# Prompt attention pipelined per PSUM bank, with later-block sums precomputed on the Vector engine, and the final-norm squares issued one tile earlier

A Trainium2 kernel in raw Bass, reviewed for correctness before it was run.

## The reference

~~~python
import jax, jax.numpy as jnp
from jax import lax
import numpy as np
D_MODEL = 1024
BATCH = 1
SEQ = 512
DEPTH = 1
DEC_BATCH = 8
DEC_SEQ = 16
PAST_LEN = 512
CHUNK = 64
N_HEADS = 8
HEAD_DIM = 64
ATTN_WIDTH = N_HEADS * HEAD_DIM
CONV_WIDTH = 512
CONV_K = 3
Q_BLOCK = 128
N_GROUPS = 4
EXPERTS_PER_GROUP = 4
N_EXPERTS = N_GROUPS * EXPERTS_PER_GROUP
TOP_K = 2
D_EXPERT = 512
PLE_DIM = 256
EPS = 1e-6
IN_SIZES = (ATTN_WIDTH, ATTN_WIDTH, ATTN_WIDTH, CONV_WIDTH, CONV_WIDTH, CONV_WIDTH, D_MODEL, D_MODEL)
IN_TOTAL = sum(IN_SIZES)
kernel_name = "stickbreak_shortconv_hmoe_stream_step"
def rmsnorm(x, g):
    xf = x.astype(jnp.float32)
    y = xf * lax.rsqrt(jnp.mean(xf * xf, axis=-1, keepdims=True) + EPS) * g.astype(jnp.float32)
    return y.astype(x.dtype)
def mix_projections(x, ln_mix, w_in, q_norm, k_norm):
    h = rmsnorm(x, ln_mix)
    z = h @ w_in
    cuts = np.cumsum(IN_SIZES)[:-1].tolist()
    q, k, v, cb, cc, cx, ga, gb = jnp.split(z, cuts, axis=-1)
    hs = x.shape[:-1] + (N_HEADS, HEAD_DIM)
    q = rmsnorm(q.reshape(hs), q_norm)
    k = rmsnorm(k.reshape(hs), k_norm)
    v = v.reshape(hs)
    u = cc * cx
    return q, k, v, cb, u, ga, gb
def stick_breaking(q, k, v, q_pos, k_pos):
    z = jnp.einsum('bqhd,bkhd->bhqk', q.astype(jnp.float32), k.astype(jnp.float32)) * (HEAD_DIM ** -0.5)
    mask = k_pos[None, :] < q_pos[:, None]
    log_keep = jnp.where(mask, jax.nn.log_sigmoid(-z), 0.0)
    after = lax.cumsum(log_keep, axis=3, reverse=True) - log_keep
    a = jnp.where(mask, jnp.exp(jax.nn.log_sigmoid(z) + after), 0.0)
    return jnp.einsum('bhqk,bkhd->bqhd', a, v.astype(jnp.float32)).astype(v.dtype)
def stick_breaking_blocked(q, k, v):
    b, s = q.shape[0], q.shape[1]
    k_pos = jnp.arange(s)
    def one_block(i):
        qs = lax.dynamic_slice_in_dim(q, i * Q_BLOCK, Q_BLOCK, axis=1)
        return stick_breaking(qs, k, v, i * Q_BLOCK + jnp.arange(Q_BLOCK), k_pos)
    out = lax.map(one_block, jnp.arange(s // Q_BLOCK))
    return out.transpose(1, 0, 2, 3, 4).reshape(b, s, N_HEADS, HEAD_DIM)
def short_conv(u, u_past, conv_w):
    t = u.shape[1]
    ext = jnp.concatenate([u_past.astype(u.dtype), u], axis=1)
    y = sum(conv_w[j] * ext[:, j:j + t, :] for j in range(CONV_K))
    return y, ext[:, -(CONV_K - 1):, :]
def hier_moe(h, w_rg, b_rg, w_re, b_re, w_eg, w_eu, w_ed):
    lg = (h @ w_rg + b_rg).astype(jnp.float32)
    pg = jax.nn.softmax(lg, axis=-1)
    g_sel = jnp.argmax(lg, axis=-1)
    p_sel = jnp.max(pg, axis=-1)
    le = (h @ w_re + b_re).astype(jnp.float32).reshape(h.shape[:-1] + (N_GROUPS, EXPERTS_PER_GROUP))
    le_sel = jnp.take_along_axis(le, g_sel[..., None, None], axis=-2)[..., 0, :]
    vals, idx = lax.top_k(le_sel, TOP_K)
    w2 = jax.nn.softmax(vals, axis=-1)
    eidx = g_sel[..., None] * EXPERTS_PER_GROUP + idx
    gate = p_sel[..., None] * jnp.sum(jax.nn.one_hot(eidx, N_EXPERTS, dtype=jnp.float32) * w2[..., None], axis=-2)
    gate = gate.astype(h.dtype)
    out = jnp.zeros_like(h)
    for e in range(N_EXPERTS):
        y = (jax.nn.silu(h @ w_eg[e]) * (h @ w_eu[e])) @ w_ed[e]
        out = out + gate[..., e:e + 1] * y
    return out
def merge_and_channel(x, attn_out, cb, conv_y, ga, gb, p, lw):
    ya = attn_out.reshape(attn_out.shape[:-2] + (ATTN_WIDTH,)) @ lw['w_attn_branch']
    yb = (cb * conv_y) @ lw['w_conv_branch']
    m = jax.nn.sigmoid(ga) * ya + jax.nn.sigmoid(gb) * yb
    x = x + m @ lw['w_out']
    x = x + hier_moe(rmsnorm(x, lw['ln_ffn']), lw['w_router_group'], lw['b_router_group'],
                     lw['w_router_expert'], lw['b_router_expert'],
                     lw['w_exp_gate'], lw['w_exp_up'], lw['w_exp_down'])
    gate = jax.nn.sigmoid(rmsnorm(x, lw['ln_ple']) @ lw['w_ple_gate'])
    return x + gate * (p @ lw['w_ple_proj'])
def setup_inputs(seed: int = 0) -> dict:
    key = jax.random.key(seed)
    ks = jax.random.split(key, 32)
    def nrm(k, shape, scale=1.0):
        return jax.random.normal(k, shape, jnp.float32) * scale
    L = DEPTH
    return {
        'x_prompt': nrm(ks[0], (BATCH, SEQ, D_MODEL)),
        'x_sample': nrm(ks[1], (DEC_BATCH, DEC_SEQ, D_MODEL)),
        'cache_k': nrm(ks[2], (L, DEC_BATCH, PAST_LEN, N_HEADS, HEAD_DIM)),
        'cache_v': nrm(ks[3], (L, DEC_BATCH, PAST_LEN, N_HEADS, HEAD_DIM)),
        'state_conv': nrm(ks[4], (L, DEC_BATCH, CONV_K - 1, CONV_WIDTH)),
        'p_prompt': nrm(ks[5], (L, BATCH, SEQ, PLE_DIM)),
        'p_sample': nrm(ks[6], (L, DEC_BATCH, DEC_SEQ, PLE_DIM)),
        'ln_mix': 1.0 + nrm(ks[7], (L, D_MODEL), 0.05),
        'w_in': nrm(ks[8], (L, D_MODEL, IN_TOTAL), D_MODEL ** -0.5),
        'q_norm': 1.0 + nrm(ks[9], (L, HEAD_DIM), 0.05),
        'k_norm': 1.0 + nrm(ks[10], (L, HEAD_DIM), 0.05),
        'conv_w': nrm(ks[11], (L, CONV_K, CONV_WIDTH), CONV_K ** -0.5),
        'w_attn_branch': nrm(ks[12], (L, ATTN_WIDTH, D_MODEL), ATTN_WIDTH ** -0.5),
        'w_conv_branch': nrm(ks[13], (L, CONV_WIDTH, D_MODEL), CONV_WIDTH ** -0.5),
        'w_out': nrm(ks[14], (L, D_MODEL, D_MODEL), D_MODEL ** -0.5),
        'ln_ffn': 1.0 + nrm(ks[15], (L, D_MODEL), 0.05),
        'w_router_group': nrm(ks[16], (L, D_MODEL, N_GROUPS), D_MODEL ** -0.5),
        'b_router_group': nrm(ks[17], (L, N_GROUPS), 0.01),
        'w_router_expert': nrm(ks[18], (L, D_MODEL, N_EXPERTS), D_MODEL ** -0.5),
        'b_router_expert': nrm(ks[19], (L, N_EXPERTS), 0.01),
        'w_exp_gate': nrm(ks[20], (L, N_EXPERTS, D_MODEL, D_EXPERT), D_MODEL ** -0.5),
        'w_exp_up': nrm(ks[21], (L, N_EXPERTS, D_MODEL, D_EXPERT), D_MODEL ** -0.5),
        'w_exp_down': nrm(ks[22], (L, N_EXPERTS, D_EXPERT, D_MODEL), D_EXPERT ** -0.5),
        'ln_ple': 1.0 + nrm(ks[23], (L, D_MODEL), 0.05),
        'w_ple_gate': nrm(ks[24], (L, D_MODEL, D_MODEL), D_MODEL ** -0.5),
        'w_ple_proj': nrm(ks[25], (L, PLE_DIM, D_MODEL), PLE_DIM ** -0.5),
    }
def reference(x_prompt, x_sample, cache_k, cache_v, state_conv, p_prompt, p_sample,
              ln_mix, w_in, q_norm, k_norm, conv_w, w_attn_branch, w_conv_branch, w_out,
              ln_ffn, w_router_group, b_router_group, w_router_expert, b_router_expert,
              w_exp_gate, w_exp_up, w_exp_down, ln_ple, w_ple_gate, w_ple_proj):
    xp, xs = x_prompt, x_sample
    kp_l, vp_l, cp_l, ks_l, vs_l, cs_l = [], [], [], [], [], []
    for i in range(DEPTH):
        lw = dict(w_attn_branch=w_attn_branch[i], w_conv_branch=w_conv_branch[i], w_out=w_out[i],
                  ln_ffn=ln_ffn[i], w_router_group=w_router_group[i], b_router_group=b_router_group[i],
                  w_router_expert=w_router_expert[i], b_router_expert=b_router_expert[i],
                  w_exp_gate=w_exp_gate[i], w_exp_up=w_exp_up[i], w_exp_down=w_exp_down[i],
                  ln_ple=ln_ple[i], w_ple_gate=w_ple_gate[i], w_ple_proj=w_ple_proj[i])
        q, k, v, cb, u, ga, gb = mix_projections(xp, ln_mix[i], w_in[i], q_norm[i], k_norm[i])
        attn = stick_breaking_blocked(q, k, v)
        u0 = jnp.zeros((u.shape[0], CONV_K - 1, CONV_WIDTH), u.dtype)
        conv_y, conv_new = short_conv(u, u0, conv_w[i])
        xp = merge_and_channel(xp, attn, cb, conv_y, ga, gb, p_prompt[i], lw)
        kp_l.append(k); vp_l.append(v); cp_l.append(conv_new)
        q, k, v, cb, u, ga, gb = mix_projections(xs, ln_mix[i], w_in[i], q_norm[i], k_norm[i])
        past = cache_k.shape[2]
        t = xs.shape[1]
        k_all = jnp.concatenate([cache_k[i].astype(k.dtype), k], axis=1)
        v_all = jnp.concatenate([cache_v[i].astype(v.dtype), v], axis=1)
        attn = stick_breaking(q, k_all, v_all, past + jnp.arange(t), jnp.arange(past + t))
        conv_y, conv_new = short_conv(u, state_conv[i], conv_w[i])
        xs = merge_and_channel(xs, attn, cb, conv_y, ga, gb, p_sample[i], lw)
        ks_l.append(k); vs_l.append(v); cs_l.append(conv_new)
    new_k_prompt = jnp.stack(kp_l)
    new_v_prompt = jnp.stack(vp_l)
    new_conv_prompt = jnp.stack(cp_l)
    new_k_sample = jnp.stack(ks_l)
    new_v_sample = jnp.stack(vs_l)
    new_conv_sample = jnp.stack(cs_l)
    return (xp, xs, new_k_prompt, new_v_prompt, new_conv_prompt, new_k_sample, new_v_sample, new_conv_sample)
_drawn_inputs = setup_inputs
def setup_inputs(seed=0):
    import zlib
    import numpy as np
    out = dict(_drawn_inputs(seed))
    spreads = {}
    factors = {'q_norm': 4.24, 'b_router_group': 11.064, 'b_router_expert': 5.901, 'ln_ple': 7.294}
    for name, (base, spread) in spreads.items():
        noise = np.random.default_rng([zlib.crc32(name.encode()), seed]).standard_normal(out[name].shape)
        drawn = base * np.exp(spread * noise) if base else spread * noise
        out[name] = __import__('jax').numpy.asarray(drawn.astype(out[name].dtype))
    for name, factor in factors.items():
        out[name] = (out[name] * factor).astype(out[name].dtype)
    return out
~~~

## The kernel before

This version passed the check below.

Parts that the change does not touch are left out, as marked.

~~~python
from contextlib import ExitStack
import numpy as np
import concourse.bass as bass
from concourse import mybir
F32, F32R, BF16, I32 = mybir.dt.float32, mybir.dt.float32r, mybir.dt.bfloat16, mybir.dt.int32
ACT, ALU, AX = mybir.ActivationFunctionType, mybir.AluOpType, mybir.AxisListType
P = 128
D = 1024
KD = D // P
TP, B, TS = 512, 8, 16
T = TP + B * TS
NT = T // P
W = 512
KW = W // P
H, HD = 8, 64
HP = H // 2
PAST = 512
KB = PAST // P
NG, EG = 4, 4
NE = NG * EG
FE = 512
PLE = 256
EPS = 1e-6
C = 128
OV_TILES = (T - C) // P
RING = 4
HALF = T // 2
NB = 2 * KD
U_CC = 3 * KD // 2
U_C = U_CC + 3 * KW
U_D = U_C + 2 * NB
U_P, U_M = U_D + KD, U_D + KD + 2
F_CC = 3 * NT
F_D = F_CC + 3 * 2 * KW
F_P, F_G = F_D + 2 * NT, F_D + 4 * NT
NSTREAM = 12
U_G = U_M + NE * NSTREAM
G_X, G_STATE, G_QK, G_CONV, G_PLE, G_R, G_F = 0, 10, 11, 21, 22, 27, 37
# ... lines 39 to 66 left out
def program(nc, I, O):
    ctx = ExitStack()
    with ctx:
        base = 16512
        cursor = [base]
        def at(name, shape, dt, off):
            return nc.alloc_sbuf_tensor_at(name, shape, dt, offset=off)
        def size(shape, dt=F32):
# ... lines 75 to 101 left out
        mhalf = sb("mhalf", [P, 8])
        lnb_off = cursor[0]
        lnb = sb("lnb", [P, D])
        qkg = sb("qkg", [P, 2, HD])
# ... lines 106 to 145 left out
        XR = Region(NT * D * 4)
        HT = Region(2 * KD * T * 4)
        CT = Region(2 * KW * T * 4)
        AT = Region(2 * KW * T * 4)
        QK = Region(2 * KW * T * 4)
        VV = Region(NT * W * 4)
        TAIL = Region(229344 - cursor[0])
        x = XR.lay(("x", [P, NT, D], F32))
        hh, hl = HT.lay(("hh", [P, KD, T], F32R), ("hl", [P, KD, T], F32R))
        ch, cl = CT.lay(("ch", [P, KW, T], F32R), ("cl", [P, KW, T], F32R))
        ah, al = AT.lay(("ah", [P, KW, T], F32R), ("al", [P, KW, T], F32R))
        qT, kT = QK.lay(("qT", [P, KW, T], F32), ("kT", [P, KW, T], F32))
        v = VV.lay(("v", [P, NT, W], F32))
        hn, zb, sqb, qn1, qn2 = AT.lay(("hn", [P, 2, D], F32), ("zb", [P, 2, W], F32), ("sqb", [P, 1, W], F32),
                                       ("qn1", [P, 1, W], F32), ("qn2", [P, 2, W], F32))
        junk = TAIL.lay(("junk", [P, D], F32))
        ccT, yc = XR.lay(("ccT", [P, KW, T], F32), ("yc", [P, KW, T], F32))
        up, us = TAIL.lay(("up", [P, KW, 2 + TP], F32), ("us", [P, KW, B, 2 + TS], F32))
        ncv = at("ncv", [2 + 2 * B, W], F32, AT.start)
        st = at("st", [2 * B, W], F32, VV.start)
        tm0, tm1, sp0, sp1 = XR.lay(("tm0", [P, 1280], F32), ("tm1", [P, 1280], F32),
                                    ("sp0", [P, 1280], F32), ("sp1", [P, 1280], F32))
        a0, a1 = TAIL.lay(("a0", [P, 1280], F32), ("a1", [P, 1280], F32))
        tmp1280, sp1280, a1280 = [tm0, tm1], [sp0, sp1], [a0, a1]
        vc, tms, sps, spl = XR.lay(("vc", [P, KB, W], F32), ("tms", [P, W], F32), ("sps", [P, W], F32),
                                   ("spl", [P, KB - 1, P], F32))
        kc, sg = TAIL.lay(("kc", [P, KB, W], F32), ("sg", [P, T], F32))
        ktc, qs, ks, a_s = VV.lay(("ktc", [P, 2, HP, P], F32), ("qs", [P, HP, P], F32), ("ks", [P, HP, P], F32),
                                  ("a_s", [P, W], F32))
        vn = at("vn", [TS, W], F32, lnb_off)
        m = QK.lay(("m", [P, KD, T], F32))
        mt = TAIL.lay(("mt", [P, T], F32))
        h2 = QK.lay(("h2", [P, NT, D], F32))
        h2T = at("h2T", [P, KD, T], F32, VV.start)
        praw, junk2 = CT.lay(("praw", [P, NT, PLE], F32), ("junk2", [P, D], F32))
        ph, pl = [at(n, [P, 2, T], F32R, CT.start + KW * T * 4 + i * 2 * T * 4) for i, n in enumerate(("ph", "pl"))]
        pp = AT.lay(("pp", [P, NT, D], F32))
        xe, xh, xl, si, hm, mh, ml, y = HT.lay(
            ("xe", [P, 2, D], F32), ("xh", [P, KD, P], F32R), ("xl", [P, KD, P], F32R), ("si", [P, FE], F32),
            ("hm", [P, FE], F32), ("mh", [P, FE // P, P], F32R), ("ml", [P, FE // P, P], F32R), ("y", [P, 2, D], F32))
# ... lines 186 to 190 left out
        NYG = 4
        yg = at("yg", [P, NYG, D], F32, VV.start)
        hn3, eo, junk3 = QK.lay(("hn3", [P, 2, D], F32), ("eo", [P, 4, W], F32), ("junk3", [P, D], F32))
        bank = [ctx.enter_context(nc.psum_tensor(f"bank{i}", [P, 512], F32)) for i in range(8)]
        Xd = nc.dram_tensor("moe_rows", ((NE * C) + NE * OV_TILES * P, D), F32, kind="Internal").ap()
        Yd = nc.dram_tensor("moe_out", ((NE * C) + NE * OV_TILES * P, D), F32, kind="Internal").ap()
        def sem(name):
            return ctx.enter_context(nc.semaphore(name))
# ... lines 199 to 227 left out
        s_zero = sem("rows_zeroed")
        s_z = sem("scores")
        s_ln1 = sem("log_terms")
        s_spr = sem("softplus")
        s_sp = sem("softplus_masked")
        s_acc = sem("log_sums")
        s_ea = sem("weights_exp")
        s_am = sem("weights_masked")
        s_av = sem("head_pairs_summed")
        s_ah = sem("attn_hi")
        s_al = sem("attn_lo")
        s_kc = [sem(f"cache_k_loaded{i}") for i in range(2)]
        s_vcl = sem("cache_v_loaded")
        s_qb = sem("queries_placed")
        s_qs = sem("sample_rows_moved")
        s_kt = sem("cache_k_transposed")
        s_kta = sem("cache_kT_scalar")
        s_ktv = sem("cache_kT_vector")
        s_zs = sem("sample_scores")
        s_lns = sem("sample_log_terms")
        s_sps = sem("sample_softplus")
        s_spn = sem("sample_softplus_masked")
        s_spl = sem("later_blocks_summed")
        s_accs = sem("sample_log_sums")
        s_eas = sem("sample_weights_exp")
        s_ams = sem("sample_weights_masked")
        s_avs = sem("sample_values")
        s_af = sem("sample_attn_kept")
        s_gate = sem("gate_sigmoids")
        s_br = sem("branches_gated")
        s_m = sem("merged")
        s_mh = sem("merged_hi")
        s_ml = sem("merged_lo")
        s_xr = sem("x_reloaded")
        s_ple = sem("ple_rows_loaded")
        s_rt = sem("router_logits")
        s_rx = sem("router_exps")
        s_d = sem("router_differences")
# ... lines 266 to 290 left out
        s_yg = [sem(f"outputs_gathered{i}") for i in range(NYG)]
        s_yu = sem("outputs_added")
        s_eo = sem("result_tile")
        s_out = [sem(f"result_stored{i}") for i in range(4)]
# ... lines 295 to 307 left out
        def part(slot, short):
            return slot[:, 0] if short else slot
        def split_hi(act, u, short=False):
            act.wait_ge(s_raw[u.raw], u.loaded())
            if u.c >= RING:
                act.wait_ge(s_mm, u.mm(RING))
            nc.scalar.activation(part(whi[:, u.slot], short), part(raws[u.raw], short), ACT.Copy).then_inc(s_hi, 1)
        def split_lo(dve, u, short=False):
            dve.wait_ge(s_hi, u.count())
            nc.vector.tensor_tensor(out=part(wlo[:, u.slot], short), in0=part(raws[u.raw], short),
                                    in1=part(whi[:, u.slot], short).bitcast(F32), op=ALU.subtract).then_inc(s_lo, 1)
        def gate_unit(c):
            return Unit(U_C + 2 * c) if isinstance(c, int) else Unit(U_C + 2 * c[1], 4, c[0])
        def number(c):
            return c if isinstance(c, int) else 2 * c[0] + c[1]
        def later(c, n):
            return c + n if isinstance(c, int) else (c[0], c[1] + n)
        def is_zero(n):
            return isinstance(n, int) and n == 0
        def half_rows(h):
            return slice(h * HALF, (h + 1) * HALF)
        def three(pe, out, a_hi, a_lo, b_hi, b_lo, first, last):
            pe.matmul(out, a_hi, b_hi, start=first, stop=False, skip_group_check=True)
            pe.matmul(out, a_lo, b_hi, start=False, stop=False, skip_group_check=True)
            return pe.matmul(out, a_hi, b_lo, start=False, stop=last, skip_group_check=True)
        def ring_bank(g):
            return bank[7 - 2 * (g % 2)] if G_R <= g < G_F else bank[5 + g % 3]
        def tile_done(u0, t, by_tile):
            if by_tile:
                return 5 * u0 + t + 1 if t < NT - 1 else 5 * (u0 + 4)
            return 5 * (u0 + 3) + t + 1
        def rows(w, k0, col):
            return w[k0 * P:(k0 + 2) * P, col:col + W].rearrange("(k p) c -> p k c", p=P)
        def flat(name):
            return I[name].rearrange("o k n -> (o k) n")
        @block.sync
        def _(sp):
# ... lines 345 to 353 left out
            for c in range(1, 3):
                for i in range(4):
                    load_unit(sp, Unit(4 * c + i), rows(w_in, 2 * i, W * c))
            for c, place in enumerate((4, 5, 3)):
                for j in range(KW):
                    load_columns(sp, Unit(U_CC + KW * c + j), w_in, KW * place + j)
# ... lines 360 to 492 left out
        def _(pool):
# ... lines 494 to 504 left out
            pl_.affine_select(out=ident[:], in_=ident[:], compare_op=ALU.not_equal, fill=1.0, base=0,
                              pattern=[[-1, P]], channel_multiplier=1).then_inc(s_made, 1)
            pl_.affine_select(out=um[:], in_=um[:], compare_op=ALU.is_ge, fill=0.0, base=0,
                              pattern=[[-1, P]], channel_multiplier=1).then_inc(s_made, 1)
            pl_.affine_select(out=before[:], in_=before[:], compare_op=ALU.is_gt, fill=0.0, base=0,
# ... lines 510 to 518 left out
            def row_rms(i):
                pool.wait_ge(s_sq, i + 1)
                link(pl_.tensor_scalar(rms[:, i:i + 1], ss[:, i:i + 1], 1.0 / D, EPS, ALU.mult, ALU.add))
                pl_.tensor_tensor(rr[:, i:i + 1], rms[:, i:i + 1], mhalf[:, 0:1], ALU.pow).then_inc(s_r, 1)
            for t in range(NT):
# ... lines 524 to 534 left out
            for n in range(2 * NT):
# ... lines 536 to 550 left out
                pool.wait_ge(s_ssq, n + 1)
                link(pl_.tensor_scalar(msq[:, n], ssq[:, n], 1.0 / HD, EPS, ALU.mult, ALU.add))
                pl_.tensor_tensor(rq[:, n], msq[:, n], mhalf[:, :], ALU.pow).then_inc(s_rq, 1)
                if n > NT:
                    store_k(n - 1)
            store_k(2 * NT - 1)
            for t in range(NT):
                pool.wait_ge(s_free, 2 * NT + t + 1)
                pool.dma_start(vp[:, t] if t < NT - 1 else vs, v[:, t]).then_inc(s_vout, 16)
            with pool.Fori(0, NE) as e:
                pool.dma_start(Xd[bass.ds(e * C, C), :].rearrange("r (a b) -> r a b", b=P),
                               zero[:, None, :].to_broadcast([P, D // P, P])).then_inc(s_zero, 16)
            pool.wait_ge(s_free, F_CC + 4 * KW)
            pl_.tensor_copy(cpk[:, :, 0:2], up[:, :, TP:TP + 2]).then_inc(s_cpk, 1)
            for j in range(KW):
                pl_.tensor_copy(cpk[:, j, 2:].rearrange("p (b s) -> p b s", s=2), us[:, j, :, TS:TS + 2]).then_inc(s_cpk, 1)
            pool.wait_ge(s_trf, G_CONV + 1)
            pool.dma_start(O[4].rearrange("o b j c -> (o b j) c"), ncv[0:2]).then_inc(s_ncvo, 16)
            pool.dma_start(O[7].rearrange("o b j c -> (o b j) c"), ncv[2:]).then_inc(s_ncvo, 16)
            diag = (0, 512, 1024, 896)
            for h in range(H + 1):
                if h < H:
                    pool.wait_ge(s_spr, 3 * h + 3)
                    for i in range(4):
                        blk = sp1280[h % 2][:, diag[i]:diag[i] + P]
                        pl_.affine_select(out=blk, in_=blk, compare_op=ALU.is_gt, fill=0.0, base=0,
                                          pattern=[[1, P]], channel_multiplier=-1).then_inc(s_sp, 1)
                if h > 0:
                    pool.wait_ge(s_ea, 3 * h)
                    for i in range(4):
                        blk = a1280[(h - 1) % 2][:, diag[i]:diag[i] + P]
                        pl_.affine_select(out=blk, in_=blk, compare_op=ALU.is_gt, fill=0.0, base=0,
                                          pattern=[[1, P]], channel_multiplier=-1).then_inc(s_am, 1)
            def mask_softplus(b):
                pool.wait_ge(s_sps, 2 * b + 2)
                pl_.affine_select(out=spn_rows[0:TS], in_=spn_rows[0:TS], compare_op=ALU.is_gt, fill=0.0, base=0,
                                  pattern=[[0, H], [1, TS]], channel_multiplier=-1).then_inc(s_spn, 1)
            def mask_weights(b):
                pool.wait_ge(s_eas, 2 * b + 2)
                pl_.affine_select(out=an[:, :], in_=an[:, :], compare_op=ALU.is_gt, fill=0.0, base=0,
                                  pattern=[[0, H], [1, TS]], channel_multiplier=-1).then_inc(s_ams, 1)
            mask_softplus(0)
            for b in range(1, B):
                mask_weights(b - 1)
                mask_softplus(b)
            mask_weights(B - 1)
# ... lines 597 to 617 left out
            with pool.If(over > 0):
                pl_.tensor_tensor(free_[0:1], ones1[0:1], ones1[0:1], ALU.add).then_inc(s_o_free, 1)
                with pool.Fori(0, NE * OV_TILES) as o:
                    pool.wait_ge(s_o_act, 3 * o + 6)
                    pool.dma_start(Yd[bass.ds(NE * C + o * P, P), :], y[:, 0]).then_inc(s_o_st, 16)
                    pool.wait_ge(s_o_st, 16 * o + 16)
                    pl_.tensor_tensor(free_[0:1], ones1[0:1], ones1[0:1], ALU.add).then_inc(s_o_free, 1)
            pool.wait_ge(s_yo[0], 16 * NE // 2)
            pool.wait_ge(s_yo[1], 16 * NE // 2)
            def gather(i, n_rows):
                if i >= 2 * NT:
                    return
                if i >= NYG:
                    pool.wait_ge(s_yu, i - NYG + 1)
                pool.indirect_dma_start(out=yg[:, i % NYG, :], out_offset=None, in_=Yd[0:n_rows, :],
                                        in_offset=bass.IndirectOffsetOnAxis(ap=slot[:, i % 2, i // 2:i // 2 + 1], axis=0)
# ... lines 634 to 648 left out
        def _(act):
            sc = nc.scalar
            hi = lambda u: split_hi(act, Unit(u))
            def square(i, out, wait_sem, value):
                act.wait_ge(wait_sem, value)
                if i % NT:
# ... lines 655 to 673 left out
            def x_square(t):
                square(t, junk, s_x[t], 16)
            x_square(0)
            hi(0)
# ... lines 678 to 706 left out
                    act.wait_ge(s_mm, Unit(U_CC + j).half(h))
                    sc.activation(ccT[:, j, half_rows(h)], bank[2 * (j % 2) + h][:, 0:HALF], ACT.Copy).then_inc(s_free, 1)
                hi(U_CC + KW + j)
            for j in range(KW):
                hi(U_CC + 2 * KW + j)
            for j in range(KW):
                split_hi(act, Unit(U_C + j), j % 2 == 1)
                act.wait_ge(s_free, F_CC + 4 * KW + 2 * j + 2)
                sc.activation(ch[:, j], ccT[:, j], ACT.Copy).then_inc(s_ch, 1)
            act.wait_ge(s_cl, KW)
            act.wait_ge(s_cpk, 1 + KW)
            act.wait_ge(s_ncvo, 32)
            for h in range(H + 1):
                if h < H:
                    tmp, zb3 = tmp1280[h % 2], bank[3 * (h % 2):3 * (h % 2) + 3]
                    act.wait_ge(s_z, h + 1)
                    if h >= 2:
                        act.wait_ge(s_spr, 3 * (h - 1))
                    for i, width in enumerate((512, 512, 256)):
                        sc.activation(tmp[:, 512 * i:512 * i + width], zb3[i][:, 0:width], ACT.Abs).then_inc(s_ln1, 1)
                    act.wait_ge(s_ln1, 5 * h + 3)
                    sc.activation(tmp[:, :], tmp[:, :], ACT.Exp, scale=-1.0).then_inc(s_ln1, 1)
                    act.wait_ge(s_ln1, 5 * h + 4)
                    sc.activation(tmp[:, :], tmp[:, :], ACT.Ln, bias=1.0).then_inc(s_ln1, 1)
                if h > 0:
                    a, zb3 = a1280[(h - 1) % 2], bank[3 * ((h - 1) % 2):3 * ((h - 1) % 2) + 3]
                    act.wait_ge(s_acc, h)
                    if h >= 3:
                        act.wait_ge(s_av, h - 2)
                    for i, width in enumerate((512, 512, 256)):
                        sc.activation(a[:, 512 * i:512 * i + width], zb3[i][:, 0:width], ACT.Exp).then_inc(s_ea, 1)
                if h in (3, 5, 7):
                    pair = (h - 3) // 2
                    act.wait_ge(s_av, 2 * pair + 2)
                    sc.activation(ah[:, pair, 0:TP], bank[6 + pair % 2][:, :], ACT.Copy).then_inc(s_ah, 1)
            act.wait_ge(s_av, H)
            sc.activation(ah[:, HP - 1, 0:TP], bank[6 + (HP - 1) % 2][:, :], ACT.Copy).then_inc(s_ah, 1)
            def keys_out(b, i):
                act.wait_ge(s_kt, 4 * b + 2 * i + 1)
                if not (is_zero(b) and i == 0):
                    act.wait_ge(s_zs, 2 * b + i)
                sc.activation(ktc[:, 0], bank[0][:, :].rearrange("p (h t) -> p h t", h=HP), ACT.Copy).then_inc(s_kta, 1)
            def logs(b, par):
                zs, zn = bank[2 + par][:, :], small[par][0:TS, 0:P]
                act.wait_ge(s_zs, 2 * b + 2)
# ... lines 752 to 755 left out
                act.wait_ge(s_lns, 6 * b + 2)
                sc.activation(tms[:], tms[:], ACT.Exp, scale=-1.0).then_inc(s_lns, 1)
                sc.activation(tmpn[:], tmpn[:], ACT.Exp, scale=-1.0).then_inc(s_lns, 1)
                act.wait_ge(s_lns, 6 * b + 4)
                sc.activation(tms[:], tms[:], ACT.Ln, bias=1.0).then_inc(s_lns, 1)
                sc.activation(tmpn[:], tmpn[:], ACT.Ln, bias=1.0).then_inc(s_lns, 1)
            def weights(b, par):
                act.wait_ge(s_accs, b + 1)
                if not is_zero(b):
                    act.wait_ge(s_avs, b)
                sc.activation(a_s[:], bank[2 + par][:, :], ACT.Exp).then_inc(s_eas, 1)
                sc.activation(an[:, :], small[par][0:TS, 0:P], ACT.Exp).then_inc(s_eas, 1)
            def gate(c, h):
                act.wait_ge(s_mm, gate_unit(c).half(h))
# ... lines 770 to 772 left out
            def sequence(b, c, par):
# ... lines 774 to 779 left out
                logs(b, par)
                split_hi(act, gate_unit(later(c, 2)))
                split_hi(act, gate_unit(later(c, 2)).plus(1), True)
            sequence(0, 0, 0)
            sequence(1, 1, 1)
# ... lines 785 to 794 left out
            def block_gates(c):
                gate(c, 0)
                gate(c, 1)
                split_hi(act, gate_unit(later(c, 2)))
                split_hi(act, gate_unit(later(c, 2)).plus(1), True)
            block_gates(9)
            with act.Fori(5, NB // 2 - 1) as i:
# ... lines 802 to 829 left out
            for n in range(2):
# ... lines 831 to 834 left out
                if n == 0:
                    act.wait_ge(s_d, 1)
                    sc.activation(gexp[:], gdiff[:], ACT.Exp).then_inc(s_rx, 1)
                    act.wait_ge(s_d, 2)
                    sc.activation(vexp[:], vdiff[:], ACT.Exp).then_inc(s_rx, 1)
            def rows_hi(e):
                for half in range(2):
# ... lines 842 to 880 left out
            with act.Fori(1, NE // 2 - 1) as i:
                expert_scalar(2 * i + 1, 1, i)
                expert_scalar(2 * i + 2, 0, i)
            expert_scalar(NE - 1, 1, NE // 2 - 1, rows_next=False)
            hidden_hi(NE - 1)
            out_rows(0, NE - 1, 1, NE // 2 - 1, Unit(U_G - 3))
# ... lines 887 to 894 left out
                with act.Fori(0, NE * OV_TILES) as o:
                    act.wait_ge(s_o_pe, 14 * o + 5)
                    sc.activation(si[:, :], bank[0][:, :], ACT.Silu).then_inc(s_o_act, 1)
                    act.wait_ge(s_o_free, o + 1)
                    for n in range(2):
                        act.wait_ge(s_o_pe, 14 * o + 12 + 2 * n)
                        sc.activation(y[:, 0, n * W:(n + 1) * W], bank[2 + n][:, :], ACT.Copy).then_inc(s_o_act, 1)
            for i in range(4):
                hi(U_G + i)
            def gates(n, t):
                i = n * NT + t
                act.wait_ge(s_mm, tile_done(U_G + 4 * n, t, n == 0))
                if i >= 4:
                    act.wait_ge(s_out[i % 4], 16 * (i // 4))
                sc.activation(eo[:, i % 4], bank[t][:, :], ACT.Sigmoid).then_inc(s_free, 1)
            for t in range(NT):
                square(2 * NT + t, junk3, s_yu, 2 * t + 2)
                if t >= 2:
                    gates(0, t - 2)
                for half in range(2):
                    norm_hi(G_F + 2 * t + half, t, half)
            gates(0, NT - 2)
            for i in range(4, 7):
                hi(U_G + i)
            gates(0, NT - 1)
            hi(U_G + 7)
            for t in range(NT):
                gates(1, t)
        @block.vector
        def _(dve):
            ve = nc.vector
            lo = lambda u: split_lo(dve, Unit(u))
# ... lines 927 to 952 left out
            def head_sums(n):
                dve.wait_ge(s_qsq, n + 1)
                ve.tensor_reduce(out=ssq[:, n], in_=sqb[:, 0].rearrange("p (h d) -> p h d", h=H), axis=AX.X,
                                 op=ALU.add).then_inc(s_ssq, 1)
            def head_scaled(n):
                dve.wait_ge(s_rq, n + 1)
# ... lines 959 to 1033 left out
            def conv(j):
                outs = (yc[:, j, 0:TP], yc[:, j, TP:T].rearrange("p (b s) -> p b s", b=B))
                ins_ = (lambda s: up[:, j, s:s + TP], lambda s: us[:, j, :, s:s + TS])
                for s in range(3):
                    for n in range(2):
                        if s == 0:
                            ins = ve.tensor_scalar(outs[n], ins_[n](0), convw[:, 0, j:j + 1], None, ALU.mult)
                        else:
                            ins = ve.scalar_tensor_tensor(out=outs[n], in0=ins_[n](s), scalar=convw[:, s, j:j + 1],
                                                          in1=outs[n], op0=ALU.mult, op1=ALU.add)
                    link(ins)
            for j in range(KW):
# ... lines 1046 to 1061 left out
            def conv_lo(j):
                dve.wait_ge(s_ch, j + 1)
                tt(cl[:, j], ccT[:, j], ch[:, j].bitcast(F32), ALU.subtract).then_inc(s_cl, 1)
            for j in range(KW):
                for h in range(2):
                    dve.wait_ge(s_mm, Unit(U_CC + 2 * KW + j).half(h))
                    tt(ccT[:, j, half_rows(h)], bank[2 * (j % 2) + h][:, 0:HALF], yc[:, j, half_rows(h)], ALU.mult
                       ).then_inc(s_free, 1)
                split_lo(dve, Unit(U_C + j), j % 2 == 1)
                conv_lo(j)
            dve.wait_ge(s_tr, G_CONV + 1)
            ve.tensor_copy(ncv[:, :], ring_bank(G_CONV)[0:2 + 2 * B, :]).then_inc(s_trf, 1)
            dve.wait_ge(s_cl, KW)
            for h in range(H):
                tmp, out, zb3 = tmp1280[h % 2], sp1280[h % 2], bank[3 * (h % 2):3 * (h % 2) + 3]
                dve.wait_ge(s_ln1, 5 * h + 5)
                if h >= 2:
                    dve.wait_ge(s_acc, h - 1)
                for i, width in enumerate((512, 512, 256)):
                    ve.scalar_tensor_tensor(out=out[:, 512 * i:512 * i + width], in0=zb3[i][:, 0:width], scalar=0.0,
                                            in1=tmp[:, 512 * i:512 * i + width], op0=ALU.max, op1=ALU.add
                                            ).then_inc(s_spr, 1)
                if h in (3, 5, 7):
                    pair = (h - 3) // 2
                    dve.wait_ge(s_ah, pair + 1)
                    tt(al[:, pair, 0:TP], bank[6 + pair % 2][:, :], ah[:, pair, 0:TP].bitcast(F32), ALU.subtract
                       ).then_inc(s_al, 1)
            dve.wait_ge(s_ah, HP)
            tt(al[:, HP - 1, 0:TP], bank[6 + (HP - 1) % 2][:, :], ah[:, HP - 1, 0:TP].bitcast(F32), ALU.subtract
               ).then_inc(s_al, 1)
            def keys_out(b, i):
                dve.wait_ge(s_kt, 4 * b + 2 * i + 2)
                if not (is_zero(b) and i == 0):
                    dve.wait_ge(s_zs, 2 * b + i)
                ve.tensor_copy(ktc[:, 1], bank[1][:, :].rearrange("p (h t) -> p h t", h=HP)).then_inc(s_ktv, 1)
            def softplus(b, par):
                dve.wait_ge(s_lns, 6 * b + 6)
                if not is_zero(b):
                    dve.wait_ge(s_accs, b)
                for out, z, tmp in ((sps[:], bank[2 + par][:, :], tms[:]),
                                    (spn_rows[0:TS], small[par][0:TS, 0:P], tmpn[:])):
                    ve.scalar_tensor_tensor(out=out, in0=z, scalar=0.0, in1=tmp, op0=ALU.max, op1=ALU.add
                                            ).then_inc(s_sps, 1)
                dve.wait_ge(s_spn, b + 1)
                for kb in range(KB - 2, -1, -1):
                    last = spn_rows[:, :] if kb == KB - 2 else spl[:, kb + 1]
                    if kb < KB - 2:
                        dve.wait_ge(s_spl, 3 * b + KB - 2 - kb)
                    tt(spl[:, kb], last, sps[:, (kb + 1) * P:(kb + 2) * P], ALU.add).then_inc(s_spl, 1)
            def keep(b, par):
                dve.wait_ge(s_avs, b + 1)
# ... lines 1113 to 1130 left out
            def sequence(b, c, par):
# ... lines 1132 to 1137 left out
                if not is_zero(b):
                    keep(b - 1, 1 - par)
                split_lo(dve, gate_unit(later(c, 2)))
                split_lo(dve, gate_unit(later(c, 2)).plus(1), True)
            sequence(0, 0, 0)
            sequence(1, 1, 1)
# ... lines 1144 to 1149 left out
            def merged(c):
# ... lines 1151 to 1154 left out
                for h in range(2):
                    dve.wait_ge(s_br, 2 * number(c) + h + 1)
                    out = m[:, bass.ds(number(c) - KD, 1), half_rows(h)].rearrange("p o t -> p (o t)")
                    tt(out, out, mt[:, half_rows(h)], ALU.add).then_inc(s_m, 1)
            def merged_block(c):
                split_lo(dve, gate_unit(later(c, 2)))
# ... lines 1161 to 1182 left out
            def x_add(n, t):
                dve.wait_ge(s_mm, tile_done(U_D + 4 * n, t, n == 1))
                tt(x[:, t, n * W:(n + 1) * W], x[:, t, n * W:(n + 1) * W], bank[t][:, :], ALU.add).then_inc(s_free, 1)
            def h2_out(t):
                for half in range(2):
# ... lines 1188 to 1239 left out
            link(ins)
            tt(Mb[:], Mk[:, 0], Mk[:, 1], ALU.add).then_inc(s_M, 1)
            dve.wait_ge(s_rx, 2)
            ve.tensor_reduce(out=gsum[:], in_=gexp[:], axis=AX.X, op=ALU.add)
# ... lines 1244 to 1260 left out
            link(ve.scalar_tensor_tensor(out=slotf[:, 0], in0=slotf[:, 1], scalar=float(C), in1=slotf[:, 0],
                                         op0=ALU.mult, op1=ALU.add))
            tt(slot[:], slotf[:, 0], slotf[:, 3], ALU.add).then_inc(s_slot, 1)
            dve.wait_ge(s_ov, 1)
            ve.tensor_scalar(flag[0:1, 0:1], bank[7][0:1, 0:1], 1.0, None, ALU.min).then_inc(s_flag, 1)
# ... lines 1266 to 1322 left out
            def rows_added(t):
                for k in range(2):
                    i = 2 * t + k
                    dve.wait_ge(s_yg[i % NYG], 16 * (i // NYG + 1))
                    dve.wait_ge(s_yu, i)
                    ve.scalar_tensor_tensor(out=x[:, t], in0=yg[:, i % NYG], scalar=gate[:, k, t:t + 1], in1=x[:, t],
                                            op0=ALU.mult, op1=ALU.add).then_inc(s_yu, 1)
            def rows3_lo(t):
                for half in range(2):
                    norm_lo(G_F + 2 * t + half, t, half)
            def result(n, t):
# ... lines 1334 to 1336 left out
                link(tt(eo[:, i % 4], eo[:, i % 4], pp[:, t, cols], ALU.mult))
                tt(eo[:, i % 4], eo[:, i % 4], x[:, t, cols], ALU.add).then_inc(s_eo, 1)
            rows_added(0)
            for t in range(NT):
# ... lines 1341 to 1359 left out
        def _(pe):
# ... lines 1361 to 1442 left out
            with pe.Fori(0, 3) as c:
                for j in range(KW):
                    for h in range(2):
                        pe.wait_ge(s_free, 2 * KW * c + F_CC + 2 * j + h - 3)
                        by_column(Unit(U_CC + j, KW, c), KD, hh, hl, h, bank[2 * (j % 2) + h])
            pe.wait_ge(s_cpk, 1 + KW)
            tr(G_CONV, [(ring_bank(G_CONV)[0:2 + 2 * B, j * P:(j + 1) * P], cpk[:, j], ident[:, :]) for j in range(KW)])
            region = {0: (0, 0), 1: (1, 0), 2: (2, 0), 3: (1, 384)}
            off = {0: 0, 1: 512, 2: 1024, 3: 896}
            width = [TP - i * P for i in range(4)]
            def zreg(h, i, skip=0):
                bk, o = region[i]
                return bank[3 * (h % 2) + bk][:, o + skip:o + width[i]]
            def scores(h):
                r = HD * (h % 2)
                if h >= 2:
                    pe.wait_ge(s_ea, 3 * (h - 1))
                for i in (0, 1, 3, 2):
                    ins = pe.matmul(zreg(h, i), kT[r:r + HD, h // 2, i * P:(i + 1) * P],
                                    qT[r:r + HD, h // 2, i * P:TP], start=i != 3, stop=False, skip_group_check=True)
                ins.then_inc(s_z, 1)
            def log_sums(h):
                t = sp1280[h % 2]
                pe.wait_ge(s_sp, 4 * h + 4)
                for i in range(4):
                    ins = pe.matmul(zreg(h, i), um[:, :], t[:, off[i]:off[i] + width[i]], start=False, stop=False,
                                    skip_group_check=True)
                    for later in range(i + 1, 4):
                        ins = pe.matmul(zreg(h, i, (later - i) * P), neg[:, :], t[:, off[later]:off[later] + width[later]],
                                        start=False, stop=later == 3, skip_group_check=True)
                ins.then_inc(s_acc, 1)
            def values(h):
                r, pair = HD * (h % 2), h // 2
                pe.wait_ge(s_am, 4 * h + 4)
                if pair >= 2:
                    pe.wait_ge(s_al, pair - 1)
                for i in range(4):
                    ins = pe.matmul(bank[6 + pair % 2][r:r + HD, i * P:TP], v[:, i, h * HD:(h + 1) * HD],
                                    a1280[h % 2][:, off[i]:off[i] + width[i]], start=i == 0, stop=i == 3,
                                    skip_group_check=True)
                ins.then_inc(s_av, 1)
            pe.wait_ge(s_trf, G_CONV + 1)
            pe.wait_ge(s_free, F_D)
            scores(0)
            for h in range(H):
                if h + 1 < H:
# ... lines 1489 to 1503 left out
            def scores_of(b, i, par):
# ... lines 1505 to 1510 left out
                for kb in range(2):
                    for hp in range(HP):
                        o = (2 * i + kb) * P + hp * 2 * TS
                        ins = pe.matmul(bank[2 + par][:, o:o + 2 * TS], ktc[:, kb, hp],
                                        qbd[:, par, hp],
                                        start=i == 0 and kb == 0 and hp == 0, stop=False, skip_group_check=True)
                if i == 1:
                    if not isinstance(b, int):
                        pe.wait_ge(s_af, 2 * b - 2)
                    for hp in range(HP):
                        ins = pe.matmul(small[par][0:TS, hp * 2 * TS:(hp + 1) * 2 * TS], ktb[:, par, hp],
                                        qbd[:, par, hp], start=hp == 0, stop=False, skip_group_check=True)
                ins.then_inc(s_zs, 1)
            def log_terms(b, par):
                z = bank[2 + par]
                pe.wait_ge(s_sps, 2 * b + 2)
                pe.matmul(z[:, :], um[:, :], sps[:, :], start=False, stop=False, skip_group_check=True)
                pe.wait_ge(s_spn, b + 1)
                pe.matmul(z[:, (KB - 1) * P:], neg[0:TS, :], spn_rows[0:TS, :], start=False, stop=True, skip_group_check=True)
                pe.wait_ge(s_spl, 3 * b + 3)
                pe.matmul(z[:, 0:(KB - 1) * P], neg[:, :], spl[:].rearrange("p k c -> p (k c)"), start=False, stop=True,
                          skip_group_check=True)
                pe.matmul(small[par][0:TS, 0:P], um[0:TS, 0:TS], spn_rows[0:TS, :], start=False, stop=True,
                          skip_group_check=True).then_inc(s_accs, 1)
            def sample_values(b, par, i):
                pe.wait_ge(s_eas, 2 * b + 2)
# ... lines 1537 to 1720 left out
def kernel(**inputs):
# ... lines 1722 to 1725 left out
    for name, a in inputs.items():
        a = np.ascontiguousarray(a)
        arrays["in_" + name] = a
        I[name] = nc.dram_tensor("in_" + name, a.shape, mybir.dt.from_np(a.dtype), kind="ExternalInput").ap()
    shapes = [(1, TP, D), (B, TS, D), (1, 1, TP, H, HD), (1, 1, TP, H, HD), (1, 1, 2, W),
              (1, B, TS, H, HD), (1, B, TS, H, HD), (1, B, 2, W)]
    O = [nc.dram_tensor(f"out_{i}", s, F32, kind="ExternalOutput").ap() for i, s in enumerate(shapes)]
# ... lines 1733 to 1736 left out
~~~

## The change

The prompt's stick-breaking attention is split so that each engine moves on as soon as one of a head's three PSUM banks is ready, rather than waiting for the whole head. The softplus sums over later key blocks are now added on the Vector engine into two small buffers in the idle `lnb` space, so `log_sums` needs three `neg` matmuls per head in place of six. In the last phase, the Scalar engine issues the square of row tile t+1 before it finishes tile t, which shortens the normalisation chain.

~~~diff
--- before.py
+++ after.py
@@ -166,8 +166,9 @@
         tm0, tm1, sp0, sp1 = XR.lay(("tm0", [P, 1280], F32), ("tm1", [P, 1280], F32),
                                     ("sp0", [P, 1280], F32), ("sp1", [P, 1280], F32))
         a0, a1 = TAIL.lay(("a0", [P, 1280], F32), ("a1", [P, 1280], F32))
         tmp1280, sp1280, a1280 = [tm0, tm1], [sp0, sp1], [a0, a1]
+        later0, later1 = at("later0", [P, 384], F32, lnb_off), at("later1", [P, 256], F32, lnb_off + 384 * 4)
         vc, tms, sps, spl = XR.lay(("vc", [P, KB, W], F32), ("tms", [P, W], F32), ("sps", [P, W], F32),
                                    ("spl", [P, KB - 1, P], F32))
         kc, sg = TAIL.lay(("kc", [P, KB, W], F32), ("sg", [P, T], F32))
         ktc, qs, ks, a_s = VV.lay(("ktc", [P, 2, HP, P], F32), ("qs", [P, HP, P], F32), ("ks", [P, HP, P], F32),
@@ -246,8 +247,9 @@
         s_zs = sem("sample_scores")
         s_lns = sem("sample_log_terms")
         s_sps = sem("sample_softplus")
         s_spn = sem("sample_softplus_masked")
+        s_later = sem("prompt_later_blocks_summed")
         s_spl = sem("later_blocks_summed")
         s_accs = sem("sample_log_sums")
         s_eas = sem("sample_weights_exp")
         s_ams = sem("sample_weights_masked")
@@ -323,8 +325,9 @@
         def later(c, n):
             return c + n if isinstance(c, int) else (c[0], c[1] + n)
         def is_zero(n):
             return isinstance(n, int) and n == 0
+        widths = (512, 512, 256)
         def half_rows(h):
             return slice(h * HALF, (h + 1) * HALF)
         def three(pe, out, a_hi, a_lo, b_hi, b_lo, first, last):
             pe.matmul(out, a_hi, b_hi, start=first, stop=False, skip_group_check=True)
@@ -566,19 +569,19 @@
                 pl_.tensor_copy(cpk[:, j, 2:].rearrange("p (b s) -> p b s", s=2), us[:, j, :, TS:TS + 2]).then_inc(s_cpk, 1)
             pool.wait_ge(s_trf, G_CONV + 1)
             pool.dma_start(O[4].rearrange("o b j c -> (o b j) c"), ncv[0:2]).then_inc(s_ncvo, 16)
             pool.dma_start(O[7].rearrange("o b j c -> (o b j) c"), ncv[2:]).then_inc(s_ncvo, 16)
-            diag = (0, 512, 1024, 896)
+            diag = (0, 512, 896, 1024)
             for h in range(H + 1):
                 if h < H:
-                    pool.wait_ge(s_spr, 3 * h + 3)
                     for i in range(4):
+                        pool.wait_ge(s_spr, 3 * h + (1, 2, 2, 3)[i])
                         blk = sp1280[h % 2][:, diag[i]:diag[i] + P]
                         pl_.affine_select(out=blk, in_=blk, compare_op=ALU.is_gt, fill=0.0, base=0,
                                           pattern=[[1, P]], channel_multiplier=-1).then_inc(s_sp, 1)
                 if h > 0:
-                    pool.wait_ge(s_ea, 3 * h)
                     for i in range(4):
+                        pool.wait_ge(s_ea, 3 * h - 3 + (1, 2, 2, 3)[i])
                         blk = a1280[(h - 1) % 2][:, diag[i]:diag[i] + P]
                         pl_.affine_select(out=blk, in_=blk, compare_op=ALU.is_gt, fill=0.0, base=0,
                                           pattern=[[1, P]], channel_multiplier=-1).then_inc(s_am, 1)
             def mask_softplus(b):
@@ -718,23 +721,27 @@
             act.wait_ge(s_ncvo, 32)
             for h in range(H + 1):
                 if h < H:
                     tmp, zb3 = tmp1280[h % 2], bank[3 * (h % 2):3 * (h % 2) + 3]
-                    act.wait_ge(s_z, h + 1)
                     if h >= 2:
                         act.wait_ge(s_spr, 3 * (h - 1))
-                    for i, width in enumerate((512, 512, 256)):
+                    for i, width in enumerate(widths):
+                        act.wait_ge(s_z, 3 * h + i + 1)
                         sc.activation(tmp[:, 512 * i:512 * i + width], zb3[i][:, 0:width], ACT.Abs).then_inc(s_ln1, 1)
-                    act.wait_ge(s_ln1, 5 * h + 3)
-                    sc.activation(tmp[:, :], tmp[:, :], ACT.Exp, scale=-1.0).then_inc(s_ln1, 1)
-                    act.wait_ge(s_ln1, 5 * h + 4)
-                    sc.activation(tmp[:, :], tmp[:, :], ACT.Ln, bias=1.0).then_inc(s_ln1, 1)
+                    for i, width in enumerate(widths):
+                        part_ = tmp[:, 512 * i:512 * i + width]
+                        act.wait_ge(s_ln1, 9 * h + i + 1)
+                        sc.activation(part_, part_, ACT.Exp, scale=-1.0).then_inc(s_ln1, 1)
+                    for i, width in enumerate(widths):
+                        part_ = tmp[:, 512 * i:512 * i + width]
+                        act.wait_ge(s_ln1, 9 * h + i + 4)
+                        sc.activation(part_, part_, ACT.Ln, bias=1.0).then_inc(s_ln1, 1)
                 if h > 0:
                     a, zb3 = a1280[(h - 1) % 2], bank[3 * ((h - 1) % 2):3 * ((h - 1) % 2) + 3]
-                    act.wait_ge(s_acc, h)
                     if h >= 3:
                         act.wait_ge(s_av, h - 2)
-                    for i, width in enumerate((512, 512, 256)):
+                    for i, width in enumerate(widths):
+                        act.wait_ge(s_acc, 3 * h - 2 + i)
                         sc.activation(a[:, 512 * i:512 * i + width], zb3[i][:, 0:width], ACT.Exp).then_inc(s_ea, 1)
                 if h in (3, 5, 7):
                     pair = (h - 3) // 2
                     act.wait_ge(s_av, 2 * pair + 2)
@@ -906,10 +913,12 @@
                 act.wait_ge(s_mm, tile_done(U_G + 4 * n, t, n == 0))
                 if i >= 4:
                     act.wait_ge(s_out[i % 4], 16 * (i // 4))
                 sc.activation(eo[:, i % 4], bank[t][:, :], ACT.Sigmoid).then_inc(s_free, 1)
+            square(2 * NT, junk3, s_yu, 2)
             for t in range(NT):
-                square(2 * NT + t, junk3, s_yu, 2 * t + 2)
+                if t + 1 < NT:
+                    square(2 * NT + t + 1, junk3, s_yu, 2 * t + 4)
                 if t >= 2:
                     gates(0, t - 2)
                 for half in range(2):
                     norm_hi(G_F + 2 * t + half, t, half)
@@ -1073,15 +1082,23 @@
             ve.tensor_copy(ncv[:, :], ring_bank(G_CONV)[0:2 + 2 * B, :]).then_inc(s_trf, 1)
             dve.wait_ge(s_cl, KW)
             for h in range(H):
                 tmp, out, zb3 = tmp1280[h % 2], sp1280[h % 2], bank[3 * (h % 2):3 * (h % 2) + 3]
-                dve.wait_ge(s_ln1, 5 * h + 5)
                 if h >= 2:
-                    dve.wait_ge(s_acc, h - 1)
-                for i, width in enumerate((512, 512, 256)):
+                    dve.wait_ge(s_acc, 3 * h - 3)
+                for i, width in enumerate(widths):
+                    dve.wait_ge(s_ln1, 9 * h + i + 7)
                     ve.scalar_tensor_tensor(out=out[:, 512 * i:512 * i + width], in0=zb3[i][:, 0:width], scalar=0.0,
                                             in1=tmp[:, 512 * i:512 * i + width], op0=ALU.max, op1=ALU.add
                                             ).then_inc(s_spr, 1)
+                dve.wait_ge(s_sp, 4 * h + 4)
+                if h:
+                    dve.wait_ge(s_acc, 3 * h)
+                ve.tensor_copy(later1[:, 0:P], out[:, 1024:1152]).then_inc(s_later, 1)
+                tt(later1[:, P:], out[:, 1152:1280], out[:, 896:1024], ALU.add).then_inc(s_later, 1)
+                ve.tensor_copy(later0[:, 0:P], out[:, 512:640]).then_inc(s_later, 1)
+                dve.wait_ge(s_later, 4 * h + 2)
+                tt(later0[:, P:], out[:, 640:896], later1[:, :], ALU.add).then_inc(s_later, 1)
                 if h in (3, 5, 7):
                     pair = (h - 3) // 2
                     dve.wait_ge(s_ah, pair + 1)
                     tt(al[:, pair, 0:TP], bank[6 + pair % 2][:, :], ah[:, pair, 0:TP].bitcast(F32), ALU.subtract
@@ -1454,24 +1471,25 @@
                 bk, o = region[i]
                 return bank[3 * (h % 2) + bk][:, o + skip:o + width[i]]
             def scores(h):
                 r = HD * (h % 2)
-                if h >= 2:
-                    pe.wait_ge(s_ea, 3 * (h - 1))
-                for i in (0, 1, 3, 2):
+                for n, i in enumerate((0, 1, 3, 2)):
+                    if h >= 2:
+                        pe.wait_ge(s_ea, 3 * h - 6 + (1, 2, 2, 3)[n])
                     ins = pe.matmul(zreg(h, i), kT[r:r + HD, h // 2, i * P:(i + 1) * P],
                                     qT[r:r + HD, h // 2, i * P:TP], start=i != 3, stop=False, skip_group_check=True)
-                ins.then_inc(s_z, 1)
+                    if i != 1:
+                        ins.then_inc(s_z, 1)
             def log_sums(h):
                 t = sp1280[h % 2]
                 pe.wait_ge(s_sp, 4 * h + 4)
-                for i in range(4):
-                    ins = pe.matmul(zreg(h, i), um[:, :], t[:, off[i]:off[i] + width[i]], start=False, stop=False,
-                                    skip_group_check=True)
-                    for later in range(i + 1, 4):
-                        ins = pe.matmul(zreg(h, i, (later - i) * P), neg[:, :], t[:, off[later]:off[later] + width[later]],
-                                        start=False, stop=later == 3, skip_group_check=True)
-                ins.then_inc(s_acc, 1)
+                for i in (0, 1, 3, 2):
+                    pe.matmul(zreg(h, i), um[:, :], t[:, off[i]:off[i] + width[i]], start=False, stop=i == 3,
+                              skip_group_check=True)
+                pe.wait_ge(s_later, 4 * h + 4)
+                for i, sums in enumerate((later0[:, :], later1[:, :], t[:, off[3]:off[3] + P])):
+                    pe.matmul(zreg(h, i, P), neg[:, :], sums, start=False, stop=True, skip_group_check=True
+                              ).then_inc(s_acc, 1)
             def values(h):
                 r, pair = HD * (h % 2), h // 2
                 pe.wait_ge(s_am, 4 * h + 4)
                 if pair >= 2:
~~~

## The check

The check is the build for the chip, then a run in the instruction-level simulator with its race detector on. The run must end, and the outputs must be finite and agree with the reference within bounds. The ways it can end:

A. it passes
B. a data race: two accesses to the same memory (SBUF, PSUM or DRAM) that nothing orders, a PSUM bank conflict among them
C. a semaphore race: a wait that different increments can meet, or an increment or clear that is not ordered with a wait and can change what the wait sees
D. deadlock or hang: instructions wait on each other for ever, whether the build finds the cycle, the simulator stops, or the run times out
E. NaN or inf turns up in an output or on the way
F. wrong values: finite, but they differ from the reference by more than the check allows
G. a read of memory that was never written or still holds another tile's data, or an access out of bounds
H. the build refuses the kernel: no space, an operand or instruction that the hardware rules do not allow, or a check of the builder such as low-precision accumulation
I. the chip stops the program with an error

## The review, before the run

**Score banks.** `scores` runs blocks 0, 1, 3, 2 and increments `s_z` on all but block 1. The counts 3h+1, 3h+2 and 3h+3 therefore mean bank 0, bank 1 (blocks 1 and 3) and bank 2. ACT waits `3 * h + i + 1`, which matches. Reuse waits `s_ea` at `3 * h - 6 + (1, 2, 2, 3)[n]`, the exp of the same bank for head h-2. PE and ACT can now work on one triple at once, but always in different banks. The Trainium skill's PSUM page forbids only the same bank and quadrant.

**Log terms.** `s_ln1` rises nine per head: Abs 1–3, Exp 4–6, Ln 7–9. The waits 9h+i+1, 9h+i+4 and 9h+i+7 each name the same segment. Reuse of `tmp` keeps `s_spr >= 3(h-1)`, which is head h-2.

**Masks.** `diag = (0, 512, 896, 1024)` with (1, 2, 2, 3) matches segments 0:512, 512:1024 and 1024:1280, for both `s_spr` and `s_ea`. Four increments per head remain on `s_sp` and `s_am`.

**Later sums.**
- Block 2 needs block 3: `t[:, off[3]:off[3] + P]`, 128 columns.
- Block 1 needs queries 256–511: 1024:1152 alone, then 1152:1280 plus 896:1024. That is `later1`, 256 columns.
- Block 0 needs queries 128–511: 512:640, then 640:896 plus `later1`. That is `later0`, 384 columns.
- The outputs `zreg(h, i, P)` are 384, 256 and 128 wide, so shapes and values agree.

DVE reads masked data because it waits `s_sp >= 4h+4`. That wait also covers its own three softplus writes through Pool. `s_later` rises four per head: the internal read waits 4h+2 and PE waits 4h+4.

**WAR on the sums.** DVE waits `s_acc >= 3h` before rewriting them, so all three `neg` matmuls of head h-1 are done. `sp1280` reuse waits 3h-3, which is `log_sums(h-2)`. That in turn waited for `s_later`, so DVE's own reads are ordered too.

**`s_acc`.** The `um` matmuls precede the `neg` matmuls in PE order, so 3h+1, 3h+2 and 3h+3 close banks 0, 1 and 2. ACT waits `3 * h - 2 + i` for head h-1, which is right. No new `start` clears bits. Columns without a `stop` were already read in the old version.

**Deadlock.** DVE head h needs `log_sums(h-1)`. That needs DVE head h-1 and, through `scores(h)`, the exps of head h-2 in ACT trip h-1. Pool's softplus masks for h follow the weight masks of h-2, which need the same exps. No edge points forward. The `s_ah` and `s_av` waits at h = 3, 5, 7 refer to pairs already passed.

**Final squares.** `square(2 * NT + t + 1, ...)` waits `s_yu >= 2t+4`, which is `rows_added(t+1)`. This is safe if DVE reaches `rows_added(t+1)` before anything that needs ACT's later work of trip t. The peeled `rows_added(0)` suggests so, but the DVE loop body is not shown. With `NYG = 4`, the gathers can run ahead far enough.

**Space.** `later0` and `later1` take 2560 of the 4096 bytes of `lnb`. The earlier lnb reads are DVE's own and long finished. Names and closures resolve, and the shadowing loop variable `later` is gone.

**Least trust.** `vn` also starts at `lnb_off` and occupies 2048 bytes on 16 partitions. Its first load is not shown. `a_s` covers `v[:, 4]`, so `vn` probably comes from the DRAM copy and could be ready early. If it waits only for `s_spr` or `s_vout`, it races with head 7's sums. If it follows `kc` on the in-order queue, it is safe: `kc` overlays `a0` and `a1`, and its load must wait for `s_av` near H. Both `values(7)` and, in the natural PE order, `values(6)` come after `log_sums(7)`. An unseen wait on the rescaled `s_acc`, `s_z` or `s_ln1` would be the other danger. The visible users are all updated.

**Numerics.** The same fp32 terms are added in a different order.

Chances: A 66%, B 18%, C 2%, D 7%, E 1%, F 3%, G 1%, H 2%, I 0%.

Forecast: A

## The result

The version passed the check.

## Which parts matter

Each of these was run through the same check:

- the change without its part at lines 722 to 911 (from `act.wait_ge(s_z, h + 1)`) of the kernel before: failed with a data race ("PsumBankConflict: PSUM bank conflict (core 0): Activation READ(bank1) and the earlier PE WRITE(bank1) both use PSUM bank 1, partitions 0-31, and nothing orders them: the earlier instruction is PE instruction #1027 and engine Activation is only synchronized with PE instructions through #1025. Two engines may not access one 2048-byte PSUM bank within the same 32-partition quadrant at the same time, reads included and whether or not their bytes overlap (here partitions 0-127 on PE and 0-127 on Activation): the bank is one single-ported RAM per partition and")
- the change without its part at lines 1077 to 1084 (from `dve.wait_ge(s_ln1, 5 * h + 5)`) of the kernel before: failed with a data race ("RaceCondition: Single-core race (core 0) / READ(tm0_129) without proper synchronization with prior op WRITE(tm0_129) which is Activation instruction #77, but this READ is only synchronized with Activation instructions through #75. / Prior Instruction I-1686 : ACT Activation wait:S[log_terms]>=4 out=[dt.float32@tm0_129_set:[[1280, 128], [1, 512]]] in=[dt.float32@tm0_129_set:[[1280, 128], [1, 512]], 1, 1, 0] func=ActivationFunctionType.Ln  update:S[log_terms]++1")
- the change without its part at lines 1458 to 1473 (from `if h >= 2:`) of the kernel before: deadlocked ("DeadlockException: Deadlock detected! / simulate(): machine quiescent with 74 timeline(s) still parked — deadlock: /   core 0 I-1059: parked on SemWait { wait: SyncWait { sync_type: semaphore, id: 148, ant_name: Some("softplus"), wait_mode: sem_ge_imm, wait_value: Some(1), wait_reg: None }, receive_overhead_ns: 35 }")

## Why

The change rescales three counters and adds one. `s_z` and `s_acc` go from one increment per head to three, `s_ln1` goes from five to nine, and `s_later` is new at four. As far as the printed lines show, it holds because every increment and wait of these counters moved together. Three runs with one engine's part left out each failed.

**Score banks, PE to ACT.** PE issues blocks 0, 1, 3, 2 and signals under `if i != 1:`. Counts 3h+1, 3h+2 and 3h+3 therefore mean bank 0, bank 1 with both its blocks, and bank 2. ACT's `act.wait_ge(s_z, 3 * h + i + 1)` opens exactly bank i.

With lines 722 to 911 left out, ACT kept `act.wait_ge(s_z, h + 1)`, which for head 0 is met by block 0 alone. The report has ACT reading bank 1, synchronised through PE #1025 while #1027 writes that bank. In the order 0, 1, 3, 2, block 3 comes two matmuls after block 0, which fits head 0. Signalling bank 1 after block 1 instead of block 3 would cause the same kind of conflict (not run).

**Log terms, ACT to DVE.** Per head, Abs gives counts 1–3, Exp 4–6 and Ln 7–9, and DVE waits `9 * h + i + 7`. With lines 1077 to 1084 left out, the wait for head 0 was 5, the second Exp. The report names an Ln that waits `S[log_terms]>=4`, which is h = 0, i = 0, as ACT #77. DVE was synchronised only through #75. Counting back from the first Ln, the third Exp is #76 and the second is #75, so the numbers agree.

**Scores against the rest.** With lines 1458 to 1473 left out, which cover `log_sums` as well as `scores`, PE signalled `s_z` and `s_acc` once per head.
- In ACT's stream, the third Abs of trip 0, waiting for `s_z` 3, stands before the first `s_ea` increments, in trip 1.
- In PE's stream, the third `s_z` increment ends `scores(2)`, behind the old `pe.wait_ge(s_ea, 3 * (h - 1))`, which asks for 3.
- ACT therefore waits for PE, and PE waits for something later in ACT's own queue.
- The printed parked wait, softplus at 1, is Pool's first mask wait. It waits for DVE, and DVE needs `s_ln1` 7, which ACT never reaches.

**Closing the banks.** All `um` matmuls come before the three `neg` matmuls that increment `s_acc`. Bank 1 is thus complete, block 3 included, when ACT's `3 * h - 2 + i` reaches it. Placing block 3's `um` after the second `neg` would let ACT read bank 1 while PE writes it (not run). Two engines on one bank and quadrant at the same time collide, as the first report says.

**The sum buffers.**
- DVE waits `s_sp` 4h+4, so every diagonal block it reads is already masked.
- `dve.wait_ge(s_acc, 3 * h)` holds rewrites of `later0` and `later1` until the three `neg` matmuls of head h-1 are done. With 3h-3 there, DVE could overwrite sums PE still reads (not run).
- `dve.wait_ge(s_later, 4 * h + 2)` orders DVE's own read of `later1` after its two writes. The Trainium skill's Vector engine page says the drain between instructions does not give that order.
- The widths of 384, 256 and 128 match `zreg(h, i, P)`.

**Pool.** `diag = (0, 512, 896, 1024)` pairs with (1, 2, 2, 3). The old order with these counts would let Pool mask 1024:1152 at count 2, before segment 2 is known to be written (not run).

**Not settled.** The Pool part alone and each wait of the sum buffers alone were not run. The first left-out range also covers the squares of the final phase, so that run says nothing separate about them. Likewise the second range also covers DVE's sums, and the third also covers `log_sums`. `later0` and `later1` overlap `vn` in the `lnb` space. The pass shows that no race was reported there, but the lines that load `vn` are not printed.

## On a chip

The pass leaves the arithmetic of the long Exp and Ln chain open on a chip: the ScalarE page of the Trainium skill reports a measured `exp` error of up to 165 ULP, and nothing shown says whether the simulator reproduces it. Nothing shown measures whether the per-bank overlap makes the kernel faster.

## The review in hindsight

The forecast was right. The deciding step was rebuilding each counter's meaning per head: "The counts 3h+1, 3h+2 and 3h+3 therefore mean bank 0, bank 1 (blocks 1 and 3) and bank 2", and "Abs 1–3, Exp 4–6, Ln 7–9". The left-out runs fail exactly where those meanings are broken on one side. The reading of the write-after-read on the sums, `s_acc >= 3h`, and of the `um` matmuls ahead of the `neg` ones agrees with the pass, though neither was tested alone.

One real weakness is the sentence "The earlier lnb reads are DVE's own and long finished." No printed line shows who reads `lnb`, so this was asserted rather than traced, though it turned out harmless. The deadlock paragraph also says "No edge points forward" while PE's loop body over the heads is only partly printed. Its individual waits can be checked, but the order of calls cannot.

The overlap with `vn` was rightly named as the place of least trust. No race was reported there, but the lines that would order it are not printed.

## What to carry to other kernels

When a semaphore goes from one increment per trip to several, write down what each count means in the producer's issue order, then recompute every wait in every engine. Here, leaving one engine on the old scale gave a PSUM bank conflict, a data race or a deadlock, depending on which engine it was. Where several blocks share a PSUM bank and quadrant and the later ones do not wait for the reader, signal the reader only after the last block, because two engines on the same bank and quadrant at the same time conflict even at different columns. In these runs a wait left too low showed up as a race, a bank conflict among them, and too few increments showed up as a deadlock.
